# A change to a kernel

A Trainium2 kernel in raw Bass. Each change is traced through the code before it is run; then its result is given, and at the end why.

## The inputs

From the reference program:

~~~python
D_MODEL = 2048
BATCH = 1
SEQ = 256
DEPTH = 1
EPS = 1e-6
CONV_A_WIDTH = D_MODEL
CONV_A_K = 3
SSM_EXPAND = 2
SSM_D_INNER = SSM_EXPAND * D_MODEL
SSM_HEAD_DIM = 64
SSM_HEADS = SSM_D_INNER // SSM_HEAD_DIM
SSM_GROUPS = 8
SSM_STATE = 128
SSM_CONV_K = 4
SSM_CONV_DIM = SSM_D_INNER + 2 * SSM_GROUPS * SSM_STATE
SSM_CHUNK = 128
SSM_NORM_GROUP = SSM_D_INNER // SSM_GROUPS
D_FF = -(-(8 * D_MODEL) // (3 * 256)) * 256
OFF_GATE_A = 0
OFF_GATE_B = D_MODEL
OFF_A = 2 * D_MODEL
OFF_Z = OFF_A + 3 * CONV_A_WIDTH
OFF_XBC = OFF_Z + SSM_D_INNER
OFF_DT = OFF_XBC + SSM_CONV_DIM
IN_COLS = OFF_DT + SSM_HEADS
kernel_name = "hybrid_shortconv_ssd_gated_block"
_drawn_inputs = setup_inputs
def setup_inputs(seed: int = 0) -> dict:
    key = jax.random.key(seed)
    ks = jax.random.split(key, 20)
    L, D = DEPTH, D_MODEL
    f32 = jnp.float32
    def nrm(k, shape, fan_in):
        return jax.random.normal(k, shape, f32) * (fan_in ** -0.5)
    def gain(k, shape):
        return 1.0 + 0.02 * jax.random.normal(k, shape, f32)
    dt0 = jnp.exp(jax.random.uniform(ks[7], (L, SSM_HEADS), f32) * (np.log(0.1) - np.log(0.001)) + np.log(0.001))
    dt_bias = dt0 + jnp.log(-jnp.expm1(-dt0))
    a_log = jnp.log(jax.random.uniform(ks[8], (L, SSM_HEADS), f32, 1.0, 16.0))
    return {
        "x": jax.random.normal(ks[0], (BATCH, SEQ, D), f32),
        "norm_mix_g": gain(ks[1], (L, D)),
        "w_in": nrm(ks[2], (L, D, IN_COLS), D),
        "conv_a_w": nrm(ks[3], (L, CONV_A_K, CONV_A_WIDTH), CONV_A_K),
        "w_out_a": nrm(ks[4], (L, CONV_A_WIDTH, D), CONV_A_WIDTH),
        "ssm_conv_w": nrm(ks[5], (L, SSM_CONV_K, SSM_CONV_DIM), SSM_CONV_K),
        "ssm_conv_b": 0.02 * jax.random.normal(ks[6], (L, SSM_CONV_DIM), f32),
        "dt_bias": dt_bias,
        "a_log": a_log,
        "d_skip": gain(ks[9], (L, SSM_HEADS)),
        "ssm_norm_g": gain(ks[10], (L, SSM_D_INNER)),
        "w_out_ssm": nrm(ks[11], (L, SSM_D_INNER, D), SSM_D_INNER),
        "w_o": nrm(ks[12], (L, D, D), D),
        "norm_ffn_g": gain(ks[13], (L, D)),
        "w_ffn_gate": nrm(ks[14], (L, D, D_FF), D),
        "w_ffn_up": nrm(ks[15], (L, D, D_FF), D),
        "w_ffn_down": nrm(ks[16], (L, D_FF, D), D_FF),
        "norm_final_g": gain(ks[17], (D,)),
    }
def setup_inputs(seed=0):
    import zlib
    import numpy as np
    out = dict(_drawn_inputs(seed))
    spreads = {}
    factors = {'ssm_conv_b': 4.327,
     'd_skip': 7.763,
     'ssm_norm_g': 5.948,
     'norm_ffn_g': 4.508,
     'norm_final_g': 2.825}
    for name, (base, spread) in spreads.items():
        noise = np.random.default_rng([zlib.crc32(name.encode()), seed]).standard_normal(out[name].shape)
        drawn = base * np.exp(spread * noise) if base else spread * noise
        out[name] = __import__('jax').numpy.asarray(drawn.astype(out[name].dtype))
    for name, factor in factors.items():
        out[name] = (out[name] * factor).astype(out[name].dtype)
    return out
~~~

## The kernel

This version passes the check below. Parts that the changes do not touch are left out, as marked.

~~~python
import concourse.bass as bass
from concourse import mybir
from contextlib import ExitStack
import numpy as np
FP32 = mybir.dt.float32
FP32R = mybir.dt.float32r
ALU = mybir.AluOpType
ACT = mybir.ActivationFunctionType
P = 128
D_MODEL = 2048
SEQ = 256
EPS = 1e-6
D_INNER = 2 * D_MODEL
HEAD_DIM = 64
HEADS = D_INNER // HEAD_DIM
# ... lines 16 to 18 left out
CONV_DIM = D_INNER + 2 * GROUPS * STATE
CONV_K = 4
CONV_A_K = 3
D_FF = -(-(8 * D_MODEL) // (3 * 256)) * 256
# ... lines 23 to 26 left out
OFF_XBC = OFF_Z + D_INNER
OFF_DT = OFF_XBC + CONV_DIM
COLS = 512
TILES = COLS // P
KP = 2
SLOTS = 4
CHUNKS = SEQ // P
KD = D_MODEL // P
KF = D_FF // P
NP_D = KD // KP
NP_I = 2 * KD // KP
# ... lines 38 to 43 stand in the diff
PC_MIX_G = PC_CONV_B + CONV_TILES
PC_CONV_A = PC_MIX_G + KD
PC_SSM_G = PC_CONV_A + CONV_A_K * KD
PC_FFN_G = PC_SSM_G + 2 * KD
PC_ALL = PC_FFN_G + KD
PC_TABLES = -(-PC_ALL // P)
# ... lines 50 to 55 left out
N_F = N_O + BLK_D * NP_D
N_DN = N_F + BLK_F * 2 * NP_D
N_END = N_DN + BLK_D * NP_F
def hybrid_block_kernel(nc, x, norm_mix_g, w_in, conv_a_w, w_out_a, ssm_conv_w, ssm_conv_b, dt_bias,
# ... lines 60 to 62 left out
    with ctx:
# ... lines 64 to 72 left out
        Q, R, CO, W = 80, 168, 184, 189
        params = at("params", CO, [P, PC_ALL])
        ident = at("ident", CO + 1.5, [P, P])
        upto = at("upto", CO + 2, [P, P])
        after = at("after", CO + 2.5, [P, P], FP32R)
        after_f = at("after_f", CO + 3, [P, P])
        row_part = at("row_part", CO + 4.5, [P, CHUNKS, BLK_D])
        zero = at("zero", CO + 4.75, [P, 1])
        root = at("root", CO + 4.75 + 1 / 16, [P, 1])
        row_sum = at("row_sum", CO + 3.5, [P, CHUNKS])
        row_ms = at("row_ms", CO + 3.5 + 1 / 16, [P, CHUNKS])
        row_rms = at("row_rms", CO + 3.5 + 2 / 16, [P, CHUNKS])
        row_rstd = at("row_rstd", CO + 3.5 + 3 / 16, [P, CHUNKS])
# ... lines 86 to 91 left out
        par_rows = at("par_rows", Q + 32, [P, PC_TABLES, P])
        dtw_raw = at("dtw_raw", Q + 34, [P, KD, HEADS])
# ... lines 94 to 98 left out
        bias_b = at("bias_b", Q + 52, [P, HEADS])
        alog_b = at("alog_b", Q + 52.25, [P, HEADS])
# ... lines 101 to 105 left out
        S = Q + 64
# ... lines 107 to 120 left out
        skip_b = at("skip_b", S + 38.25, [P, HEADS])
# ... lines 122 to 137 left out
        h_tok = at("h_tok", R, [P, CHUNKS, D_MODEL])
        x_res = at("x_res", Q, [P, CHUNKS, D_MODEL])
        junk = at("junk", W + 8, [P, COLS])
        ff = at("ff", Q, [P, KF, 2, SEQ], FP32R)
        final_b = at("final_b", W + 10, [P, D_MODEL])
        y_out = at("y_out", 48, [P, CHUNKS, D_MODEL])
        ps = ctx.enter_context(nc.psum_tensor("ps", [P, 8, 512], FP32))
        def sem(name):
            return ctx.enter_context(nc.semaphore(name))
        weights_landed = [sem(f"weights_landed{s}") for s in range(SLOTS)]
        weights_hi, weights_split, weights_used = sem("weights_hi"), sem("weights_split"), sem("weights_used")
        x_landed = [sem(f"x_landed{c}") for c in range(CHUNKS)]
        x2_landed = sem("x2_landed")
        rows_landed, heads_landed, dtw_landed = sem("rows_landed"), sem("heads_landed"), sem("dtw_landed")
        final_landed, out_stored = sem("final_landed"), sem("out_stored")
        masks_set, masks_ready, after_ready, pads_zero = sem("masks_set"), sem("masks_ready"), sem("after_ready"), sem("pads_zero")
        params_t, params_ready = sem("params_t"), sem("params_ready")
        nrm_sum, nrm_ms, nrm_rms, nrm_rstd = sem("nrm_sum"), sem("nrm_ms"), sem("nrm_rms"), sem("nrm_rstd")
        nrm_scaled, nrm_t, nrm_hi, nrm_lo = sem("nrm_scaled"), sem("nrm_t"), sem("nrm_hi"), sem("nrm_lo")
        root_ready, zero_set = sem("root_ready"), sem("zero_set")
        dtw_hi_ok, dtw_ready, dt_sums, dt_half_kept, dt_cols_kept, dt_raw = (
            sem("dtw_hi_ok"), sem("dtw_ready"), sem("dt_sums"), sem("dt_half_kept"), sem("dt_cols_kept"), sem("dt_raw"))
        dt_step, dt_exp, heads_exp = sem("dt_step"), sem("dt_exp"), sem("heads_exp")
        cs_ready, decays_ready = sem("cs_ready"), sem("decays_ready")
        acc_copied = sem("acc_copied")
        conv_first, conv_taps, conv_act = sem("conv_first"), sem("conv_taps"), sem("conv_act")
        b_t, b_kept, c_kept, cb_ready, cb_kept = sem("b_t"), sem("b_kept"), sem("c_kept"), sem("cb_ready"), sem("cb_kept")
        now_kept = sem("now_kept")
        z_kept, x_t, xprep = sem("z_kept"), sem("x_t"), sem("xprep")
        seg_in, seg_ready, seg_exp, mix_ready = sem("seg_in"), sem("seg_ready"), sem("seg_exp"), sem("mix_ready")
        y_first, y_second, state_kept, y_sum = sem("y_first"), sem("y_second"), sem("state_kept"), sem("y_sum")
        g_sq, g_ms, g_rms, g_scaled = sem("g_sq"), sem("g_ms"), sem("g_rms"), sem("g_scaled")
        yz_t, yz_hi, yz_lo = sem("yz_t"), sem("yz_hi"), sem("yz_lo")
        g_rstd = sem("g_rstd")
        gate_done, mb_done = sem("gate_done"), sem("mb_done")
        ac_kept, ch_done, a_first, a_taps = sem("ac_kept"), sem("ch_done"), sem("a_first"), sem("a_taps")
        ch_t, a_pre_kept, b_tok_kept, a_b_t = sem("ch_t"), sem("a_pre_kept"), sem("b_tok_kept"), sem("a_b_t")
        a_done, a_hi, a_lo = sem("a_done"), sem("a_hi"), sem("a_lo")
        val_part, val_done, val_t, out_hi, out_lo = (
            sem("val_part"), sem("val_done"), sem("val_t"), sem("out_hi"), sem("out_lo"))
# ... lines 178 to 183 stand in the diff
            return ps[:, b:b + 2, :].rearrange("p b (m t) -> p (b m) t", t=SEQ)
        def per_head(ap):
            return ap.unsqueeze(2).to_broadcast([P, HEADS_G, HEAD_DIM])
        def heads_of(ap):
# ... lines 188 to 194 left out
        parameter_loads, at_row = [], 0
        for r in rows:
            done = 0
            while done < r.shape[0]:
                n = min(r.shape[0] - done, P - at_row % P)
                parameter_loads.append((par_rows[at_row % P:at_row % P + n, at_row // P, :], r[done:done + n, :]))
# ... lines 201 to 203 left out
        def _(sp):
            def load(n, c, w, row0, col):
                s = c % SLOTS
                sp.dma_start(raw[s][:, :, :],
                             w[row0:row0 + KP * P, bass.ds(col, COLS)].rearrange("(k p) n -> p k n", p=P))\
# ... lines 209 to 222 stand in the diff
                           OFF_XBC + D_INNER + GROUPS * STATE + i * COLS)
            with sp.Fori(0, GROUPS) as g:
                load_block(N_G + g * (2 * NP_D), w_in[0], NP_D, OFF_XBC + g * COLS)
                load_block(N_G + g * (2 * NP_D) + NP_D, w_in[0], NP_D, OFF_Z + g * COLS)
            with sp.Fori(1, BLK_D + 1) as i:
                n = (N_OS - (NP_D + NP_I)) + i * (NP_D + NP_I)
                load_block(n, w_in[0], NP_D, (OFF_GATE_B - COLS) + i * COLS)
# ... lines 230 to 237 left out
            sp.wait_ge(weights_used, N_O)
            for c in range(CHUNKS):
                sp.dma_start(x_res[:, c, :], x_v[:, c, :]).then_inc(x2_landed, 16)
            sp.dma_start(final_b[:, :], norm_final_g.partition_broadcast(P)).then_inc(final_landed, 16)
            with sp.Fori(1, BLK_D) as i:
                load_block(N_O + i * NP_D, w_o[0], NP_D, i * COLS)
            with sp.Fori(0, BLK_F) as i:
                load_block(N_F + i * (2 * NP_D), w_ffn_gate[0], NP_D, i * COLS)
                load_block(N_F + i * (2 * NP_D) + NP_D, w_ffn_up[0], NP_D, i * COLS)
            with sp.Fori(0, BLK_D // 2) as i:
                for c in range(2 * NP_F):
                    sp.wait_ge(weights_split, N_DN + i * (2 * NP_F) + c - (SLOTS - 1))
# ... lines 250 to 256 stand in the diff
        def _(pool):
            nc.gpsimd.memset(zero[:, :], 0.0).then_inc(zero_set, 1)
            nc.gpsimd.memset(ident[:, :], 0.0).then_inc(masks_set, 1)
# ... lines 260 to 263 left out
            nc.gpsimd.affine_select(out=ident[:, :], in_=ident[:, :], compare_op=ALU.not_equal, fill=1.0,
# ... lines 265 to 267 left out
            nc.gpsimd.affine_select(out=after_f[:, :], in_=after_f[:, :], compare_op=ALU.is_gt, fill=0.0,
                                    base=0, pattern=[[-1, P]], channel_multiplier=1).then_inc(masks_ready, 1)
            pool.wait_ge(weights_used, N_A)
# ... lines 271 to 280 stand in the diff
                if not (isinstance(n, int) and n < SLOTS):
                    act.wait_ge(weights_used, n - (SLOTS - 1))
                nc.scalar.activation(w_hi[s][:, :, :], raw[s][:, :, :], ACT.Copy).then_inc(weights_hi, 1)
            def stream(n0, pieces, steps):
                for c in range(pieces):
                    hi(n0 + c, c)
                    for f in steps.get(c, []):
                        f()
            def both(a, b):
                return {k: a.get(k, []) + b.get(k, []) for k in sorted(set(a) | set(b))}
            act.wait_ge(zero_set, 1)
            nc.scalar.activation(root[:, :], zero[:, :], ACT.Sqrt).then_inc(root_ready, 1)
            for c in range(CHUNKS):
# ... lines 294 to 313 stand in the diff
                act.wait_ge(heads_landed, 48)
                nc.scalar.activation(anow_b[:, :], alog_b[:, :], ACT.Exp).then_inc(heads_exp, 1)
            def keep_dt_half():
                act.wait_ge(dt_sums, 1)
                nc.scalar.activation(dt_half[:, :], ps[0:HEADS, 7, SEQ:2 * SEQ], ACT.Copy).then_inc(dt_half_kept, 1)
# ... lines 319 to 321 left out
            def decays():
                act.wait_ge(cs_ready, 1)
                nc.scalar.activation(dec_end[:, :], ps[:, 7, 0:HEADS], ACT.Exp).then_inc(decays_ready, 1)
                nc.scalar.activation(dec_in[:, :], ps[:, 7, HEADS:2 * HEADS], ACT.Exp).then_inc(decays_ready, 1)
# ... lines 326 to 335 left out
            def conv_first_tap(q, tile):
                def f():
# ... lines 338 to 342 left out
                    for m in range(TILES):
                        nc.scalar.activation(
                            x_conv[:, m, :], x_pre[:, m, CONV_K - 1:CONV_K - 1 + SEQ], ACT.Identity,
                            scale=params[:, bass.ds(tile + (PC_CONV_W + (CONV_K - 1) * CONV_TILES + m), 1)],
                            bias=params[:, bass.ds(tile + (PC_CONV_B + m), 1)]).then_inc(conv_first, 1)
                return f
            def conv_silu(q, dst):
                def f():
# ... lines 351 to 353 left out
                    nc.scalar.activation(dst[:, :, :], x_conv[:, :, :], ACT.Silu).then_inc(conv_act, 1)
                return f
            def keep_b(i):
                def f():
                    act.wait_ge(b_t, i + 1)
                    nc.scalar.activation(b_first[:, TILES * i:TILES * (i + 1), :].rearrange("p g n -> p (g n)"),
                                         ps[:, 6, :], ACT.Copy).then_inc(b_kept, 1)
                return f
            def keep_c(i):
                def f():
                    act.wait_ge(conv_act, 2 * i + 2)
                    nc.scalar.activation(c_last[:, TILES * i:TILES * (i + 1), :], c_feat[:, :, P:2 * P],
                                         ACT.Copy).then_inc(c_kept, 1)
# ... lines 367 to 373 left out
            for i in range(2):
                n = N_BC + 2 * i * NP_D
                steps = {9: [copy_block(2 * i, n + NP_D, 0)],
# ... lines 377 to 383 stand in the diff
                stream(n, 2 * NP_D, steps)
            def now(g):
                def f():
# ... lines 387 to 390 left out
                    nc.scalar.activation(b_now[:, :], b_first[:, bass.ds(g, 1), :].rearrange("p a n -> p (a n)"),
                                         ACT.Copy).then_inc(now_kept, 1)
                    nc.scalar.activation(c_now[:, :], c_last[:, bass.ds(g, 1), :].rearrange("p a n -> p (a n)"),
                                         ACT.Copy).then_inc(now_kept, 1)
# ... lines 395 to 410 left out
            def keep_state(g):
                def f():
# ... lines 413 to 415 left out
                    nc.scalar.activation(state_sb[:, :], ps[:, 6, :], ACT.Copy).then_inc(state_kept, 1)
                return f
            def group_squares(g):
                def f():
                    for c in range(CHUNKS):
                        act.wait_ge(y_sum, 6 * g + 6)
                        nc.scalar.activation(z_act[:, c, :], y[:, c, :], ACT.Square,
                                             accum_out=grp_sum[:, c:c + 1]).then_inc(g_sq, 1)
# ... lines 424 to 484 left out
            def a_first_tap(i, first):
                def f():
# ... lines 487 to 496 left out
                    for m in range(TILES):
                        nc.scalar.activation(
                            a_conv[:, m, :], a_pre[:, m, CONV_A_K - 1:CONV_A_K - 1 + SEQ], ACT.Copy,
                            scale=params[:, bass.ds(TILES * i + (PC_CONV_A + (CONV_A_K - 1) * KD + m), 1)])\
# ... lines 501 to 529 left out
            def h_squares(c):
                def f():
                    for t in range(CHUNKS):
                        act.wait_ge(h_sum, 2 * c + t + 1)
                        if not (isinstance(c, int) and c == 0 and t == 0):
                            act.wait_ge(h_sq, 2 * c + t)
                        nc.scalar.activation(junk[:, :], h_tok[:, t, bass.ds(c * COLS, COLS)], ACT.Square,
                                             accum_out=row_part[:, t, bass.ds(c, 1)]).then_inc(h_sq, 1)
                return f
            def keep_h_hi(c):
                def f():
                    for m in range(TILES):
                        act.wait_ge(h_t, 2 * c + m // 2 + 1)
                        nc.scalar.activation(
                            normed[:, bass.ds(TILES * c + m, 1), 0, :].rearrange("p a t -> p (a t)"),
                            ps[:, 6 + m // 2, (m % 2) * SEQ:(m % 2 + 1) * SEQ], ACT.Copy,
                            scale=params[:, bass.ds(TILES * c + (PC_FFN_G + m), 1)]).then_inc(h_hi, 1)
# ... lines 547 to 552 left out
            def h_root():
                act.wait_ge(h_ms, 1)
                nc.scalar.activation(row_rms[:, :], row_ms[:, :], ACT.Sqrt).then_inc(h_rms, 1)
            def f_own(i, first=False):
                n = N_F + i * (2 * NP_D)
                freed = (BLK_D, val_part) if first else (i + BLK_D, val_done)
                return {10: [gate(ACT.Silu, n + NP_D, *freed, scale=row_rstd)]}
            stream(N_F, 2 * NP_D, both(both(o_last(BLK_D - 1), {8: [h_root]}), f_own(0, True)))
            with act.Fori(0, BLK_F - 1) as i:
                stream((N_F + 2 * NP_D) + i * (2 * NP_D), 2 * NP_D,
                       both({5: [keep_hi(ff, i, i + BLK_D)]}, f_own(i + 1)))
# ... lines 564 to 585 stand in the diff
                s = c % SLOTS
                dve.wait_ge(weights_hi, n + 1)
                nc.vector.tensor_tensor(w_lo[s][:, :, :], raw[s][:, :, :], w_hi[s][:, :, :].bitcast(FP32),
                                        ALU.subtract).then_inc(weights_split, 1)
            def stream(n0, pieces, steps):
                for c in range(pieces):
                    lo(n0 + c, c)
                    for f in steps.get(c, []):
                        f()
            def both(a, b):
                return {k: a.get(k, []) + b.get(k, []) for k in sorted(set(a) | set(b))}
            dve.wait_ge(masks_ready, 3)
            nc.vector.tensor_copy(after[:, :], after_f[:, :]).then_inc(after_ready, 1)
            for c in range(CHUNKS):
# ... lines 600 to 613 stand in the diff
                    dve.wait_ge(nrm_hi, 2 * b + 2)
                    for j in range(2):
                        t = 2 * b + j
                        nc.vector.scalar_tensor_tensor(
                            out=normed[:, t, 1, :], in0=ps[:, b, j * SEQ:(j + 1) * SEQ],
# ... lines 619 to 626 stand in the diff
                                        ALU.subtract).then_inc(dtw_ready, 1)
            def keep_dt_cols():
                dve.wait_ge(dt_half_kept, 1)
                nc.vector.tensor_tensor(dt_cols[:, :], ps[0:HEADS, 7, 0:SEQ], dt_half[:, :], ALU.add)\
# ... lines 631 to 641 left out
            def dt_argument():
                dve.wait_ge(dt_raw, 1)
                dve.wait_ge(heads_landed, 48)
# ... lines 645 to 670 left out
            def conv_tap(q, tile, j):
                def f():
                    before = 12 * q + 4 * (CONV_K - 2 - j)
                    for m in range(TILES):
# ... lines 675 to 678 left out
                        nc.vector.scalar_tensor_tensor(
                            out=x_conv[:, m, :], in0=x_pre[:, m, j:j + SEQ],
                            scalar=params[:, bass.ds(tile + (PC_CONV_W + j * CONV_TILES + m), 1)],
                            in1=x_conv[:, m, :], op0=ALU.mult, op1=ALU.add).then_inc(conv_taps, 1)
                return f
            def keep_cb(i):
                def f():
                    dve.wait_ge(cb_ready, i + 1)
                    for c in range(CHUNKS):
                        nc.vector.tensor_tensor(cb[:, TILES * i:TILES * (i + 1), c, :],
                                                ps[:, 6 + c, :].rearrange("p (g l) -> p g l", l=P),
                                                upto[:, :].unsqueeze(1).to_broadcast([P, TILES, P]), ALU.mult)\
# ... lines 691 to 693 left out
            def conv_steps(q, tile, s):
                return {s: [conv_tap(q, tile, 2)], s + 1: [conv_tap(q, tile, 1)], s + 2: [conv_tap(q, tile, 0)]}
            def c_steps(i):
                return both(conv_steps(2 * i + 1, C_TILE + TILES * i, 2), {9: [keep_cb(i)]})
# ... lines 698 to 704 stand in the diff
                stream(N_BC + 2 * i * NP_D, 2 * NP_D, steps)
            def seg_input(g, b):
                c, h = b // 2, HEADS_G * g + 4 * (b % 2)
                def f():
# ... lines 709 to 718 left out
            def seg_mix(g, b):
                def f():
                    dve.wait_ge(seg_exp, 4 * g + b + 1)
                    nc.vector.tensor_tensor(
                        mix[:, b, :, :], mix[:, b, :, :],
                        cb[:, bass.ds(g, 1), b // 2, :].to_broadcast([P, 4, P]), ALU.mult).then_inc(mix_ready, 1)
# ... lines 725 to 860 left out
            def oa_value(i, first):
                def f():
# ... lines 863 to 869 left out
                    nc.vector.tensor_tensor(val[:, :, :], val[:, :, :], merged_b[:, :, bass.ds(COLS * i, COLS)],
                                            ALU.add).then_inc(val_done, 1)
# ... lines 872 to 878 left out
            def sum_h(c):
                def f():
                    dve.wait_ge(weights_used, N_O + NP_D + c * NP_D)
                    dve.wait_ge(x2_landed, 16 * CHUNKS)
                    bank = 2 * (c % 2) if isinstance(c, int) else None
                    for t in range(CHUNKS):
                        nc.vector.tensor_tensor(h_tok[:, t, bass.ds(c * COLS, COLS)], ps[:, bank + t, :],
                                                x_res[:, t, bass.ds(c * COLS, COLS)], ALU.add).then_inc(h_sum, 1)
                return f
            def keep_h_lo(c):
                def f():
                    for m in range(TILES):
                        dve.wait_ge(h_hi, 4 * c + 2 * (m // 2) + 2)
                        nc.vector.scalar_tensor_tensor(
                            out=normed[:, TILES * c + m, 1, :],
                            in0=ps[:, 6 + m // 2, (m % 2) * SEQ:(m % 2 + 1) * SEQ],
                            scalar=params[:, PC_FFN_G + TILES * c + m:PC_FFN_G + TILES * c + m + 1],
                            in1=normed[:, TILES * c + m, 0, :].bitcast(FP32),
                            op0=ALU.mult, op1=ALU.subtract).then_inc(h_lo, 1)
                return f
            def o_last(c):
                return {2: [sum_h(c)], 5: [keep_h_lo(c)]}
# ... lines 901 to 915 stand in the diff
                    dve.wait_ge(gate_done, i + (2 * BLK_D + 1))
                    dve.wait_ge(val_t, i + BLK_D)
                    for t in range(CHUNKS):
                        ins = nc.vector.scalar_tensor_tensor(
                            out=val[:, t, :], in0=ps[:, 2 + t, :], scalar=row_rstd[:, t:t + 1],
                            in1=gate_val[:, t, :], op0=ALU.mult, op1=ALU.mult)
                    ins.then_inc(val_done, 1)
                return f
            def f_last(i):
                return {2: [f_value(i)], 5: [keep_lo(ff, i, i + BLK_D)]}
            stream(N_F, 2 * NP_D, both(o_last(BLK_D - 1), {7: [lambda: mean_square(h_sq, 2 * BLK_D, 0)],
                                                           8: [lambda: reciprocal_root(0)]}))
            with dve.Fori(0, BLK_F - 1) as i:
                stream((N_F + 2 * NP_D) + i * (2 * NP_D), 2 * NP_D, f_last(i))
            def sum_down(c):
# ... lines 931 to 957 stand in the diff
                def f():
                    s = c % SLOTS
                    for m in range(TILES):
                        out_m = ps[:, bank + m // 2, (m % 2) * SEQ:(m % 2 + 1) * SEQ]
                        for kk in range(KP):
                            k = c * KP + kk - k0
                            hi_w = w_hi[s][:, kk, m * P:(m + 1) * P]
                            lo_w = w_lo[s][:, kk, m * P:(m + 1) * P]
                            nc.tensor.matmul(out_m, hi_w, src[:, k, 0, :], start=(k == 0 and m % 2 == 0), stop=False,
                                             skip_group_check=True)
                            nc.tensor.matmul(out_m, hi_w, src[:, k, 1, :], start=False, stop=False,
                                             skip_group_check=True)
                            last = nc.tensor.matmul(out_m, lo_w, src[:, k, 0, :], start=False, stop=(k == k_all - 1),
# ... lines 971 to 980 stand in the diff
                            hi_a = src[:, k, 0, t * P:(t + 1) * P]
                            lo_a = src[:, k, 1, t * P:(t + 1) * P]
                            nc.tensor.matmul(out_t, hi_a, w_hi[s][:, kk, :], start=(k == 0), stop=False)
                            nc.tensor.matmul(out_t, hi_a, w_lo[s][:, kk, :], start=False, stop=False)
                            last = nc.tensor.matmul(out_t, lo_a, w_hi[s][:, kk, :], start=False, stop=(k == k_all - 1))
                    return last
                return f
            def stream(n0, products, steps):
                for c, multiply in enumerate(products):
                    for f in steps.get(c, []):
                        f()
                    pe.wait_ge(weights_split, n0 + c + 1)
                    multiply().then_inc(weights_used, 1)
            def both(a, b):
                return {k: a.get(k, []) + b.get(k, []) for k in sorted(set(a) | set(b))}
            def feature_block(src, bank, pieces, c0=0):
                return [features(src, c0 * KP, bank, c0 + c, pieces * KP) for c in range(pieces)]
            def token_block(src, bank, pieces, c0=0):
                return [(lambda c=c: tokens(src, c * KP, bank, c0 + c, pieces * KP)()) for c in range(pieces)]
# ... lines 1000 to 1010 stand in the diff
                    pe.wait_ge(params_ready, 1)
                for b in range(KD // 2 if c else KD // 2 - 1):
                    for j in range(2):
                        for cc in ([c] if b < 7 else range(CHUNKS)):
                            t = 2 * b + j
                            last = nc.tensor.transpose(ps[:, b, j * SEQ + cc * P:j * SEQ + (cc + 1) * P],
# ... lines 1017 to 1022 stand in the diff
                    nc.tensor.matmul(ps[0:HEADS, 7, :], dtw_hi[:, k, :], normed[:, k, :, :].rearrange("p a t -> p (a t)"),
                                     start=(k == 0), stop=False)
                    last = nc.tensor.matmul(ps[0:HEADS, 7, 0:SEQ], dtw_lo[:, k, :], normed[:, k, 0, :],
                                            start=False, stop=(k == KD - 1))
                last.then_inc(dt_sums, 1)
            def transpose_dt():
                pe.wait_ge(dt_cols_kept, 1)
                for c in range(CHUNKS):
                    last = nc.tensor.transpose(ps[:, 6, c * HEADS:(c + 1) * HEADS], dt_cols[:, c * P:(c + 1) * P],
                                               ident[0:HEADS, 0:HEADS])
                last.then_inc(dt_raw, 1)
# ... lines 1034 to 1038 left out
            def transpose_b(i):
                def f():
                    pe.wait_ge(conv_act, 2 * i + 1)
                    pe.wait_ge(*((cb_kept, 2) if i else (dt_step, 1)))
                    for m in range(TILES):
                        last = nc.tensor.transpose(ps[:, 6, m * P:(m + 1) * P], b_feat[:, m, 0:P], ident[:, :])
                    last.then_inc(b_t, 1)
                return f
            def multiply_cb(i):
                def f():
# ... lines 1049 to 1051 left out
                    for c in range(CHUNKS):
                        for m in range(TILES):
                            last = nc.tensor.matmul(ps[:, 6 + c, m * P:(m + 1) * P], b_feat[:, m, c * P:(c + 1) * P],
                                                    c_feat[:, m, c * P:(c + 1) * P], start=True, stop=True)
                    last.then_inc(cb_ready, 1)
                return f
            for i in range(2):
                steps = {15: [transpose_b(i)]}
                if i == 0:
                    steps |= {c: [wait(nrm_lo, max(4, 2 * c + 2))] for c in range(8)}
                    steps |= {8: [project_dt], 11: [transpose_dt]}
                else:
                    steps |= {0: [wait(acc_copied, 1)], 1: [running_sums], 7: [multiply_cb(0)], 8: [wait(acc_copied, 2)]}
                stream(N_BC + 2 * i * NP_D,
                       feature_block(normed, 0, NP_D) + feature_block(normed, 4, NP_D, NP_D), steps)
            def segment(g, b):
                def f():
# ... lines 1069 to 1078 left out
            def transpose_x(g):
                def f():
# ... lines 1081 to 1085 left out
                    for c in range(CHUNKS):
                        for m in range(TILES):
                            last = nc.tensor.transpose(ps[:, 6 + c, m * P:(m + 1) * P],
                                                       x_conv[:, m, c * P:(c + 1) * P], ident[:, :])
                        last.then_inc(x_t, 1)
                return f
            def own_products(c):
                for h in range(HEADS_G):
                    last = nc.tensor.matmul(ps[:, 7, h * HEAD_DIM:(h + 1) * HEAD_DIM], mix[:, 2 * c + h // 4, h % 4, :],
# ... lines 1095 to 1112 left out
            def transpose_yz(g):
                def f():
                    pe.wait_ge(g_scaled, 2 * g + 2)
                    for b in range(2):
                        for j in range(2):
                            for c in range(CHUNKS):
                                m = 2 * b + j
                                last = nc.tensor.transpose(ps[:, 6 + b, j * SEQ + c * P:j * SEQ + (c + 1) * P],
# ... lines 1121 to 1123 left out
            def own_steps(g):
                steps = {3 + 3 * b: [segment(g, b)] for b in range(4)}
# ... lines 1126 to 1133 left out
            def transpose_value(v, src, bank, ready, first, freed, done, steps_free=1):
                def f():
# ... lines 1136 to 1138 left out
                    for m in range(TILES):
                        for c in range(CHUNKS):
                            last = nc.tensor.transpose(
# ... lines 1142 to 1178 left out
            stream(N_OA + 2 * NP_D, oa_products, {0: [wait(gate_done, BLK_D + 1)],
                                                  3: [wait(b_tok_kept, BLK_D), transpose_out(0, True)],
                                                  8: [wait(val_part, 1)]})
            with pe.Fori(0, BLK_D - 2) as i:
                stream((N_OA + 4 * NP_D) + i * (2 * NP_D), oa_products,
                       {0: [wait(gate_done, i + (BLK_D + 2))], 3: [transpose_out(i + 1)], 8: [wait(val_part, i + 2)]})
            def transpose_h(c):
                def f():
# ... lines 1187 to 1189 left out
                    for b in range(2):
                        for j in range(2):
                            for t in range(CHUNKS):
                                col = c * COLS + (2 * b + j) * P
                                last = nc.tensor.transpose(ps[:, 6 + b, j * SEQ + t * P:j * SEQ + (t + 1) * P],
                                                           h_tok[:, t, col:col + P], ident[:, :])
                        last.then_inc(h_t, 1)
                return f
            for c in range(BLK_D):
                steps = ({0: [wait(gate_done, 2 * BLK_D)], 3: [transpose_out(BLK_D - 1)], 6: [wait(out_lo, BLK_D)]},
                         {0: [wait(val_part, BLK_D)], 3: [transpose_h(0)]},
                         {3: [transpose_h(1)]},
                         {0: [wait(h_sum, 4)], 3: [transpose_h(2)]})[c]
                stream(N_O + c * NP_D, token_block(merged, 2 * (c % 2), NP_D), steps)
            f_products = token_block(normed, 0, NP_D) + token_block(normed, 2, NP_D, NP_D)
            stream(N_F, f_products, {0: [wait(h_sum, 6), wait(h_lo, 12)], 3: [transpose_h(3)], 6: [wait(h_lo, 16)]})
            with pe.Fori(0, BLK_F - 1) as i:
                stream((N_F + 2 * NP_D) + i * (2 * NP_D), f_products,
                       {0: [wait(gate_done, i + (2 * BLK_D + 1))], 3: [transpose_out(i + BLK_D)],
                        8: [wait(val_done, i + (BLK_D + 1))]})
            n_val = BLK_D + BLK_F
            for i in range(BLK_D // 2):
                products = token_block(ff, 0, NP_F) + token_block(ff, 2, NP_F, NP_F)
                if i == 0:
                    steps = {0: [wait(gate_done, BLK_D + n_val)], 3: [transpose_out(n_val - 1)],
# ... lines 1215 to 1221 stand in the diff
def kernel(**inputs):
    import numpy as _np
    import concourse.bacc as _bacc
    from concourse import mybir as _mybir
# ... lines 1226 to 1238 left out
~~~

## The check

Each version is built for the chip and then run in the instruction-level simulator with its race detector on. The run must end, and the outputs must be finite and agree with the reference within bounds. A version can fail by a data race, a semaphore race, a deadlock, NaN or inf, wrong values, a read of memory that it has not written, or a refusal by the build. The simulator fills memory that was never written with NaN and refuses most reads of bytes that still belong to an earlier tile. The race detector takes semaphore waits and drains, with what follows from them, as order. Queue order serves between TensorE's matmuls and transposes, except in the row-tile case below; on another engine it does not order a compute instruction's write after an earlier compute instruction's read, whatever the distance. It also counts as data races, when nothing orders them, two engines on one PSUM bank and 32-partition quadrant, reads included; two matmuls from different row tiles of one tiling mode into one bank and quadrant; and two Pool instructions in which different Q7 cores both read or both write the same 16 partitions, the cores being counted from each operand's start partition. A wait on an engine's compute instruction covers its earlier compute instructions. Most reads of SBUF or PSUM bytes last written under another tensor's name are refused, padding included.

## Change 1, to the kernel above

~~~diff
--- before.py
+++ after.py
@@ -38,6 +38,7 @@
 NP_F = KF // KP
 BLK_D = D_MODEL // COLS
 BLK_F = D_FF // COLS
+DVE_COLS = 5 * D_MODEL // 8
 CONV_TILES = CONV_DIM // P
 PC_CONV_W = 0
 PC_CONV_B = PC_CONV_W + CONV_K * CONV_TILES
@@ -178,6 +179,7 @@
         h_sum, h_sq, h_t, h_hi, h_lo = sem("h_sum"), sem("h_sq"), sem("h_t"), sem("h_hi"), sem("h_lo")
         h_part, h_ms, h_rms, h_rstd = sem("h_part"), sem("h_ms"), sem("h_rms"), sem("h_rstd")
         d_summed, d_sq, d_gained = sem("d_summed"), sem("d_sq"), sem("d_gained")
+        d_last = sem("d_last")
         fin_ready = [sem(f"fin_ready{c}") for c in range(CHUNKS)]
         block = ctx.enter_context(nc.Block())
         def blk2(b):
@@ -209,14 +211,21 @@
                   .then_inc(weights_landed[s], 16)
             def load_block(n0, w, pieces, col, row_first=0, first=False):
                 for c in range(pieces):
+                    if first and c == SLOTS:
+                        load_dt()
                     if not (first and c < SLOTS):
                         sp.wait_ge(weights_split, n0 + c - (SLOTS - 1))
                     load(n0 + c, c, w, (row_first + c) * KP * P, col)
             x_v = x[0].rearrange("(c p) d -> p c d", p=P)
             for c in range(CHUNKS):
                 sp.dma_start(x_tok[:, c, :], x_v[:, c, :]).then_inc(x_landed[c], 16)
-            sp.dma_start(dtw_raw[:, :, :], w_in[0][:, OFF_DT:OFF_DT + HEADS].rearrange("(k p) n -> p k n", p=P))\
-              .then_inc(dtw_landed, 16)
+            for dst, src in parameter_loads:
+                sp.dma_start(dst, src).then_inc(rows_landed, 16)
+            def load_dt():
+                sp.dma_start(dtw_raw[:, :, :], w_in[0][:, OFF_DT:OFF_DT + HEADS].rearrange("(k p) n -> p k n", p=P))\
+                  .then_inc(dtw_landed, 16)
+                for dst, src in ((bias_b, dt_bias), (alog_b, a_log), (skip_b, d_skip)):
+                    sp.dma_start(dst[:, :], src[0].partition_broadcast(P)).then_inc(heads_landed, 16)
             for i in range(2):
                 load_block(N_BC + 2 * i * NP_D, w_in[0], NP_D, OFF_XBC + D_INNER + i * COLS, first=(i == 0))
                 load_block(N_BC + (2 * i + 1) * NP_D, w_in[0], NP_D,
@@ -250,7 +259,7 @@
                     load(None, c, w_ffn_down[0], (c % NP_F) * KP * P, (2 * i + c // NP_F) * COLS)
             out_v = out[0].rearrange("(c p) d -> p c d", p=P)
             for c in range(CHUNKS):
-                sp.wait_ge(fin_ready[c], 1)
+                sp.wait_ge(fin_ready[c], 2)
                 sp.dma_start(out_v[:, c, :], y_out[:, c, :]).then_inc(out_stored, 16)
             sp.wait_ge(out_stored, 16 * CHUNKS)
         @block.gpsimd
@@ -271,10 +280,6 @@
             nc.gpsimd.memset(a_pre[:, :, 0:CONV_A_K - 1], 0.0).then_inc(pads_zero, 1)
         @block.scalar
         def _(act):
-            for dst, src in parameter_loads:
-                act.dma_start(dst, src).then_inc(rows_landed, 16)
-            for dst, src in ((bias_b, dt_bias), (alog_b, a_log), (skip_b, d_skip)):
-                act.dma_start(dst[:, :], src[0].partition_broadcast(P)).then_inc(heads_landed, 16)
             def hi(n, c):
                 s = c % SLOTS
                 act.wait_ge(weights_landed[s], (n - s) * (16 // SLOTS) + 16)
@@ -294,20 +299,17 @@
                 act.wait_ge(x_landed[c], 16)
                 nc.scalar.activation(x_nrm[:, c, :], x_tok[:, c, :], ACT.Square, accum_out=row_sum[:, c:c + 1])\
                     .then_inc(nrm_sum, 1)
-            for c in range(CHUNKS):
                 act.wait_ge(nrm_ms, c + 1)
                 nc.scalar.activation(row_rms[:, c:c + 1], row_ms[:, c:c + 1], ACT.Sqrt).then_inc(nrm_rms, 1)
-            act.wait_ge(params_ready, 1)
             def norm_hi(b):
                 def f():
+                    act.wait_ge(params_ready, 1)
                     act.wait_ge(nrm_t, b + 1)
                     for j in range(2):
                         t = 2 * b + j
                         nc.scalar.activation(normed[:, t, 0, :], ps[:, b, j * SEQ:(j + 1) * SEQ], ACT.Copy,
                                              scale=params[:, PC_MIX_G + t:PC_MIX_G + t + 1]).then_inc(nrm_hi, 1)
                 return f
-            norm_hi(0)()
-            norm_hi(1)()
             def dt_weights():
                 act.wait_ge(dtw_landed, 16)
                 nc.scalar.activation(dtw_hi[:, :, :], dtw_raw[:, :, :], ACT.Copy).then_inc(dtw_hi_ok, 1)
@@ -377,7 +379,7 @@
                          10: [conv_first_tap(2 * i, B_TILE + TILES * i)],
                          13: [conv_silu(2 * i, b_feat)]}
                 if i == 0:
-                    steps |= {c: [norm_hi(c + 2)] for c in range(6)}
+                    steps |= {c: [norm_hi(0), norm_hi(1)] if c == 0 else [norm_hi(c + 1)] for c in range(7)}
                     steps = both(steps, {6: [dt_weights], 10: [keep_dt_half], 14: [dt_exponential]})
                 else:
                     steps = both(steps, both(c_steps(0), {3: [decays]}))
@@ -564,22 +566,26 @@
             def d_squares(c):
                 def f():
                     for t in range(CHUNKS):
-                        act.wait_ge(d_summed, 2 * c + t + 1)
-                        act.wait_ge(h_sq, 2 * BLK_D)
-                        if c or t:
-                            act.wait_ge(d_sq, 2 * c + t)
-                        nc.scalar.activation(junk[:, :], h_tok[:, t, c * COLS:(c + 1) * COLS], ACT.Square,
-                                             accum_out=row_part[:, t, c:c + 1]).then_inc(d_sq, 1)
-                return f
+                        square_h(c, t)
+                return f
+            def square_h(c, t):
+                act.wait_ge(d_summed, 2 * c + t + 1)
+                act.wait_ge(h_sq, 2 * BLK_D)
+                if c or t:
+                    act.wait_ge(d_sq, 2 * c + t)
+                nc.scalar.activation(junk[:, :], h_tok[:, t, c * COLS:(c + 1) * COLS], ACT.Square,
+                                     accum_out=row_part[:, t, c:c + 1]).then_inc(d_sq, 1)
             stream(N_DN, 2 * NP_F, {5: [keep_hi(ff, BLK_F - 1, BLK_D + BLK_F - 1)], NP_F + 3: [d_squares(0)]})
             stream(N_DN + 2 * NP_F, 2 * NP_F, {3: [d_squares(1)], NP_F + 3: [d_squares(2)]})
             nc.scalar.activation(root[:, :], zero[:, :], ACT.Sqrt)
-            d_squares(3)()
-            act.wait_ge(h_ms, 2)
-            nc.scalar.activation(row_rms[:, :], row_ms[:, :], ACT.Sqrt).then_inc(h_rms, 1)
-            act.wait_ge(h_rstd, 2)
-            act.wait_ge(d_gained, 2 * BLK_D)
-            nc.scalar.activation(y_out[:, 1, :], y_out[:, 1, :], ACT.Copy, scale=row_rstd[:, 1:2]).then_inc(fin_ready[1], 1)
+            for t in range(CHUNKS):
+                square_h(BLK_D - 1, t)
+                act.wait_ge(h_ms, t + 2)
+                nc.scalar.activation(row_rms[:, t:t + 1], row_ms[:, t:t + 1], ACT.Sqrt).then_inc(h_rms, 1)
+                act.wait_ge(h_rstd, t + 2)
+                act.wait_ge(d_gained, 2 * (BLK_D - 1) + t + 1)
+                nc.scalar.activation(y_out[:, t, DVE_COLS:], y_out[:, t, DVE_COLS:], ACT.Copy, scale=row_rstd[:, t:t + 1])\
+                    .then_inc(fin_ready[t], 1)
         @block.vector
         def _(dve):
             def lo(n, c):
@@ -600,14 +606,14 @@
                 dve.wait_ge(nrm_sum, c + 1)
                 nc.vector.tensor_scalar(row_ms[:, c:c + 1], row_sum[:, c:c + 1], 1.0 / D_MODEL, EPS, ALU.mult, ALU.add)\
                     .then_inc(nrm_ms, 1)
-            for c in range(CHUNKS):
                 dve.wait_ge(nrm_rms, c + 1)
                 nc.vector.reciprocal(row_rstd[:, c:c + 1], row_rms[:, c:c + 1]).then_inc(nrm_rstd, 1)
                 dve.wait_ge(nrm_rstd, c + 1)
                 nc.vector.tensor_scalar(x_nrm[:, c, :], x_tok[:, c, :], row_rstd[:, c:c + 1], None, ALU.mult)\
                     .then_inc(nrm_scaled, 1)
-            dve.wait_ge(params_t, 1)
-            nc.vector.tensor_copy(params[:, :], ps[:, 7, 0:PC_ALL]).then_inc(params_ready, 1)
+                if c == 0:
+                    dve.wait_ge(params_t, 1)
+                    nc.vector.tensor_copy(params[:, :], ps[:, 7, 0:PC_ALL]).then_inc(params_ready, 1)
             dve.wait_ge(params_ready, 1)
             def norm_lo(b):
                 def f():
@@ -619,8 +625,6 @@
                             scalar=params[:, PC_MIX_G + t:PC_MIX_G + t + 1], in1=normed[:, t, 0, :].bitcast(FP32),
                             op0=ALU.mult, op1=ALU.subtract).then_inc(nrm_lo, 1)
                 return f
-            norm_lo(0)()
-            norm_lo(1)()
             def dt_weights():
                 dve.wait_ge(dtw_hi_ok, 1)
                 nc.vector.tensor_tensor(dtw_lo[:, :, :], dtw_raw[:, :, :], dtw_hi[:, :, :].bitcast(FP32),
@@ -698,7 +702,8 @@
             for i in range(2):
                 steps = conv_steps(2 * i, B_TILE + TILES * i, 10)
                 if i == 0:
-                    steps = both(steps, {c: [norm_lo(c + 2)] for c in range(6)})
+                    steps = both(steps, {c: [norm_lo(0), norm_lo(1)] if c == 0 else [norm_lo(c + 1)]
+                                         for c in range(7)})
                     steps = both(steps, {6: [dt_weights], 10: [keep_dt_cols], 13: [dt_argument], 15: [dt_rest]})
                 else:
                     steps = both(steps, c_steps(0))
@@ -901,15 +906,16 @@
             stream(N_O, NP_D, oa_last(BLK_D - 1))
             for c in range(BLK_D - 1):
                 stream(N_O + (c + 1) * NP_D, NP_D, o_last(c))
-            def mean_square(sq, n_sq, k):
+            def mean_square(sq, n_sq, k, t0=0, t1=CHUNKS):
                 dve.wait_ge(sq, n_sq)
-                nc.vector.reduce_sum(row_sum[:, :], row_part[:, :, :], axis=mybir.AxisListType.X).then_inc(h_part, 1)
+                nc.vector.reduce_sum(row_sum[:, t0:t1], row_part[:, t0:t1, :], axis=mybir.AxisListType.X)\
+                    .then_inc(h_part, 1)
                 dve.wait_ge(h_part, k + 1)
-                nc.vector.tensor_scalar(row_ms[:, :], row_sum[:, :], 1.0 / D_MODEL, EPS, ALU.mult, ALU.add)\
+                nc.vector.tensor_scalar(row_ms[:, t0:t1], row_sum[:, t0:t1], 1.0 / D_MODEL, EPS, ALU.mult, ALU.add)\
                     .then_inc(h_ms, 1)
-            def reciprocal_root(k):
+            def reciprocal_root(k, t0=0, t1=CHUNKS):
                 dve.wait_ge(h_rms, k + 1)
-                nc.vector.reciprocal(row_rstd[:, :], row_rms[:, :]).then_inc(h_rstd, 1)
+                nc.vector.reciprocal(row_rstd[:, t0:t1], row_rms[:, t0:t1]).then_inc(h_rstd, 1)
             def f_value(i):
                 def f():
                     dve.wait_ge(weights_used, N_F + 2 * NP_D + i * (2 * NP_D))
@@ -931,27 +937,34 @@
                 def f():
                     dve.wait_ge(weights_used, N_DN + (c + 1) * NP_F)
                     for t in range(CHUNKS):
-                        part = h_tok[:, t, c * COLS:(c + 1) * COLS]
-                        nc.vector.tensor_tensor(part, part, ps[:, 2 * (c % 2) + t, :], ALU.add).then_inc(d_summed, 1)
-                return f
+                        add_down(c, t)
+                return f
+            def add_down(c, t):
+                part = h_tok[:, t, c * COLS:(c + 1) * COLS]
+                nc.vector.tensor_tensor(part, part, ps[:, 2 * (c % 2) + t, :], ALU.add).then_inc(d_summed, 1)
             def gain_h(c):
                 def f():
                     dve.wait_ge(final_landed, 16)
                     for t in range(CHUNKS):
-                        dve.wait_ge(d_summed, 2 * c + t + 1)
-                        nc.vector.tensor_tensor(y_out[:, t, c * COLS:(c + 1) * COLS], h_tok[:, t, c * COLS:(c + 1) * COLS],
-                                                final_b[:, c * COLS:(c + 1) * COLS], ALU.mult).then_inc(d_gained, 1)
-                return f
+                        apply_gain(c, t)
+                return f
+            def apply_gain(c, t):
+                dve.wait_ge(d_summed, 2 * c + t + 1)
+                nc.vector.tensor_tensor(y_out[:, t, c * COLS:(c + 1) * COLS], h_tok[:, t, c * COLS:(c + 1) * COLS],
+                                        final_b[:, c * COLS:(c + 1) * COLS], ALU.mult).then_inc(d_gained, 1)
             stream(N_DN, 2 * NP_F, both(f_last(BLK_F - 1), {NP_F + 2: [sum_down(0)], NP_F + 4: [gain_h(0)]}))
             stream(N_DN + 2 * NP_F, 2 * NP_F, {2: [sum_down(1)], 4: [gain_h(1)],
                                                NP_F + 2: [sum_down(2)], NP_F + 4: [gain_h(2)]})
-            sum_down(3)()
-            gain_h(3)()
-            mean_square(d_sq, 2 * BLK_D, 1)
-            reciprocal_root(1)
-            dve.wait_ge(h_rstd, 2)
-            nc.vector.tensor_scalar(y_out[:, 0, :], y_out[:, 0, :], row_rstd[:, 0:1], None, ALU.mult)\
-                .then_inc(fin_ready[0], 1)
+            for t in range(CHUNKS):
+                dve.wait_ge(d_last, t + 1)
+                add_down(BLK_D - 1, t)
+                apply_gain(BLK_D - 1, t)
+                mean_square(d_sq, 2 * (BLK_D - 1) + t + 1, t + 1, t, t + 1)
+                reciprocal_root(t + 1, t, t + 1)
+                dve.wait_ge(h_rstd, t + 2)
+                dve.wait_ge(d_gained, 2 * (BLK_D - 1) + t + 1)
+                nc.vector.tensor_scalar(y_out[:, t, 0:DVE_COLS], y_out[:, t, 0:DVE_COLS], row_rstd[:, t:t + 1], None,
+                                        ALU.mult).then_inc(fin_ready[t], 1)
         @block.tensor
         def _(pe):
             def features(src, k0, bank, c, k_all):
@@ -971,10 +984,10 @@
                                                     skip_group_check=True)
                     return last
                 return f
-            def tokens(src, k0, bank, c, k_all):
+            def tokens(src, k0, bank, c, k_all, tiles=range(CHUNKS)):
                 def f():
                     s = c % SLOTS
-                    for t in range(CHUNKS):
+                    for t in tiles:
                         out_t = ps[:, bank + t, :]
                         for kk in range(KP):
                             k = k0 + kk
@@ -1000,11 +1013,6 @@
             def wait(s, v):
                 return lambda: pe.wait_ge(s, v)
             pe.wait_ge(masks_ready, 3)
-            pe.wait_ge(rows_landed, 16 * len(parameter_loads))
-            for j in range(PC_TABLES):
-                n = min(P, PC_ALL - j * P)
-                last = nc.tensor.transpose(ps[:, 7, j * P:j * P + n], par_rows[0:n, j, :], ident[0:n, 0:n])
-            last.then_inc(params_t, 1)
             for c in range(CHUNKS):
                 pe.wait_ge(nrm_scaled, c + 1)
                 if c == CHUNKS - 1:
@@ -1017,6 +1025,12 @@
                                                        x_nrm[:, cc, t * P:(t + 1) * P], ident[:, :])
                     if c == CHUNKS - 1:
                         last.then_inc(nrm_t, 1)
+                if c == 0:
+                    pe.wait_ge(rows_landed, 16 * len(parameter_loads))
+                    for j in range(PC_TABLES):
+                        n = min(P, PC_ALL - j * P)
+                        last = nc.tensor.transpose(ps[:, 7, j * P:j * P + n], par_rows[0:n, j, :], ident[0:n, 0:n])
+                    last.then_inc(params_t, 1)
             def project_dt():
                 pe.wait_ge(dtw_ready, 1)
                 for k in range(KD):
@@ -1215,7 +1229,13 @@
                              NP_F - 2: [wait(out_lo, n_val)]}
                 else:
                     steps = {0: [wait(d_summed, 2)], NP_F: [wait(d_summed, 4)]}
-                stream(N_DN + i * 2 * NP_F, products, steps)
+                tail = 0 if i == 0 else SLOTS
+                stream(N_DN + i * 2 * NP_F, products[:2 * NP_F - tail], steps)
+            for t in range(CHUNKS):
+                for c in range(2 * NP_F - SLOTS, 2 * NP_F):
+                    pe.wait_ge(weights_split, N_END - 2 * NP_F + c + 1)
+                    last = tokens(ff, (c - NP_F) * KP, 2, c, KF, tiles=[t])()
+                last.then_inc(d_last, 1)
 _INS = ["x", "norm_mix_g", "w_in", "conv_a_w", "w_out_a", "ssm_conv_w", "ssm_conv_b", "dt_bias", "a_log", "d_skip",
         "ssm_norm_g", "w_out_ssm", "w_o", "norm_ffn_g", "w_ffn_gate", "w_ffn_up", "w_ffn_down", "norm_final_g"]
 _OUTS = [((1, SEQ, D_MODEL), "float32")]
~~~

### Trace

1. Hunks in order.
- `DVE_COLS = 5 * D_MODEL // 8` = 1280, a column split of `y_out`.
- New semaphore `d_last`.
- SP: parameter rows go out after the x loads. `load_dt()` (dtw_raw and three head vectors) goes out at c == 4 of the first block.
- SP end: `fin_ready[c]` waited at 2.
- ACT loses its DMAs. The Square and Sqrt loops merge, and `norm_hi(0)`, `norm_hi(1)` move into stream step 0, with the others one step later.
- ACT end: per-t square, root and scale of columns 1280 on.
- DVE start: merged loop, with the params copy after c == 0. The `norm_lo` calls shift likewise.
- DVE: `mean_square` and `reciprocal_root` take column ranges. `add_down` and `apply_gain` are split out, and the end is per t.
- PE: `tokens` takes `tiles`. Parameter transposes follow chunk 0's. The last 4 pieces run per t and increment `d_last`.

2. SP head. Does `load_dt` exist when called? It is a local defined before the `for i in range(2)` loop that calls `load_block(..., first=(i == 0))`, so the closure resolves. At c=4 it runs before `sp.wait_ge(weights_split, 1)`, so nothing blocks it. `rows_landed` still gets 16 per parameter load and PE waits for the full sum. `heads_landed` gets 3 × 16 = 48, which both readers wait for. `dtw_landed` gets 16. All waits are on full totals, so DMA completion order, which the Trainium skill's DMA page says is not guaranteed, does not matter.

3. Could the later DMAs land on bytes in other use? par_rows is at Q+32, 3·128·4 = 1.5 KiB. dtw_raw is at Q+34, 16·64·4 = 4 KiB, ending at Q+38. bias_b and alog_b sit at Q+52 and Q+52.25, skip_b at S+38.25. The old DMAs were also issued with no wait. Their readers' waits are unchanged where printed; skip_b's reader is not printed. No new order requirement appears in the printed lines.

4. Start chain, c=0. ACT squares into `x_nrm[:, 0, :]`, nrm_sum=1, and waits nrm_ms 1. DVE waits nrm_sum 1, writes `row_ms[:, 0:1]`, waits nrm_rms 1; ACT supplies it. DVE reciprocal, nrm_rstd=1, scaled x_nrm, nrm_scaled=1. DVE then waits `params_t` 1. PE passes nrm_scaled 1, transposes chunk 0 into banks 0 to 6 (`KD // 2 - 1` = 7 values), waits rows, transposes 3 tables into bank 7 and increments params_t. Does PE need DVE or ACT past this point? No, so DVE copies bank 7 and params_ready=1.

5. c=1. ACT squares chunk 1 and waits nrm_ms 2; DVE, past the params copy, supplies it. PE waits nrm_scaled 2 and also `pe.wait_ge(params_ready, 1)` before bank 7 is rewritten at b=7 with both chunks. The DVE read of bank 7 is therefore closed. Column 1 of row_sum is written while column 0 may be read: different bytes. PC_ALL = 192+48+16+48+32+16 = 352 ≤ 512, so the last table has 96 rows and fits.

6. Do ACT and DVE agree on the shifted steps? Both do b=0,1 at step 0, and b=c+1 at c=1..6, ending with b=7 at step 6. On ACT `steps |=` touches keys 0..6, while keys 9, 10, 13 already exist; dt_weights is then appended at 6 by `both`. PE piece c waits nrm_lo max(4, 2c+2). c=0: 4, given at DVE step 0. c=3: 8, after b=3 at DVE step 2. c=7: 16, after b=7 at step 6. `hi(6)` waits weights_used 3, whose piece 2 needs nrm_lo 6 from step 1. No cycle. Banks 0 and 1 are overwritten only after 4 nrm_lo increments, which follow ACT's reads through nrm_hi.

7. `hi(0)` now comes before ACT's own wait on params_ready. It waits for its weights, and `norm_hi` itself waits `params_ready` before reading params. The placement of w_hi against x_tok is in omitted lines, though par_rows at Q+32 leaves room for two 16 KiB x buffers from Q. project_dt at PE step 8 writes bank 7 after the nrm_lo 16 wait at step 7, and waits dtw_ready, fed by ACT and DVE step 6.

8. PE tail. D_FF = 5632, KF=44, NP_F=22. The last stream runs products 0..39 and `weights_used` ends at N_END−4. Who waits above that? The last `hi`, n=N_END−1, waits N_END−4: met exactly. `sum_down(2)` waits N_DN+66, below it. The old N_END wait of sum_down(3) is gone. In the tail c=40..43, k0 = 36, 38, 40, 42, slots 0..3, and the split wait reaches N_END. `start` occurred at c=22, `stop` at k=43. Slots are not reused afterwards, so t=1 can read them again.

9. PSUM. Block 3 uses banks 2+t. The NP_F wait on d_summed 4 covers sum_down(1)'s reads of banks 2 and 3. sum_down(2) reads banks 0 and 1. After d_last=1, DVE reads bank 2 while PE writes only bank 3; d_last=2 precedes the bank 3 read. `last` is the final matmul, and the tensor page of the Trainium skill says matmuls complete in program order, so one increment covers the tile.

10. End counters, t=0. d_summed was 6, becomes 7; apply_gain waits 7, d_gained=7. ACT square waits d_summed 7 and d_sq 6, giving d_sq=7. DVE mean_square waits 7, h_part 1→2 and waits k+1=2, h_ms=2. ACT waits 2, h_rms=2; DVE waits 2, h_rstd=2. Both scale after h_rstd 2 and d_gained 7. t=1: values 8, 8, d_sq 8, h_part 3, h_ms 3, h_rms 3, h_rstd 3. Each wait equals its increment. d_sq's seventh increment is (c=3, t=0), so `row_part[:, 0, 0:4]` is complete.

11. Are the small columns safe? ACT writes `row_part[:, 1, 3]` while DVE may read t=0's 16 bytes: disjoint. The write to row_rms is after h_ms 2, which covers DVE's older reciprocal. Old ACT reads of row_rstd precede h_rms 2, which DVE waits for. The `[P,1,4]` to `[P,1]` reduce is a legal SBUF form.

12. y_out. DVE covers 0..1279, ACT 1280..2047, with no shared byte. Block 2's gain (1024..1535) straddles the split, but it is among the first six d_gained increments, covered by the wait at 7 on both engines. `fin_ready[t]` gets one increment from each; SP's wait at 2 needs both. junk reuse is covered by the d_sq waits.

13. Weighing. The riskiest new access is the DVE read of bank 2 beside PE's unfinished tail, closed by `dve.wait_ge(d_last, t + 1)` and the bank split per t. Next is the mixed scaling of y_out, closed by the d_gained wait on both engines. Residual risk lies in the omitted address lines. The forecast is that the version runs to the end with matching values.

Verdict before the run: it passes the check (chance of passing: 91 in 100).

### Result

The version passed the check.

## Why change 1 passed

A near version failed with a data race:

~~~text
PsumBankConflict: PSUM bank conflict (core 0): PE WRITE(ps) and the earlier Activation READ(ps) both use PSUM bank 1, partitions 0-31, and nothing orders them: the earlier instruction is Activation instruction #10 and engine PE is only synchronized with Activation instructions through #8.
Prior Instruction I-1498 : ACT Activation out=[dt.float32r@normed_61_set+1536:[[8192, 128], [1, 256]]] in=[dt.float32@ps_set+768:[[4096, 128], [1, 256]], 0, dt.float32@params_62_set+243:[[352, 128], [1, 1]], 0] func=ActivationFunctionType.Copy  update:S[nrm_hi]++1
[cut]
~~~

From that version to this one:

~~~diff
--- before.py
+++ after.py
@@ -1073,5 +1073,5 @@
                 steps = {15: [transpose_b(i)]}
                 if i == 0:
-                    steps |= {c: [wait(nrm_lo, 2 * c + 2)] for c in range(8)}
+                    steps |= {c: [wait(nrm_lo, max(4, 2 * c + 2))] for c in range(8)}
                     steps |= {8: [project_dt], 11: [transpose_dt]}
                 else:
~~~

The tightest place is the first product of the first block. `features` writes `ps[:, bank + m // 2, ...]` for m = 0 to 3, so piece 0 overwrites banks 0 and 1, which still hold the transposed activations for t = 0 to 3. The checker's stated rule is that two engines on one PSUM bank and 32-partition quadrant must be ordered.

Before the change, ACT and DVE ran `norm_hi(0)`, `norm_hi(1)`, `norm_lo(0)` and `norm_lo(1)` ahead of the stream, so the wait on `weights_split` 1 already covered those reads. Now `hi(n0 + c, c)` and `lo(n0 + c, c)` come first, and that wait covers none of them. Only `wait(nrm_lo, max(4, 2 * c + 2))` does. At c = 0 it asks for 4, the last increment of `norm_lo(1)`, and DVE had waited for `nrm_hi` 4 before that.

The near version asks for 2 there. That proves b = 0 only, meaning ACT through #8. ACT instructions count as root 1, squares and roots 2 to 5, `hi(0)` 6, b = 0 at 7 and 8, b = 1 at 9 and 10. The message names #10, reading `ps` at 768 (bank 1, second half) with params column 243, which is `PC_MIX_G` 240 plus t = 3. PE's write to bank 1 had no order with it.

On a chip. No chip run of this version is shown, and a pass in the simulator leaves that open.

The trace in hindsight. The forecast was right. Step 6 decided it: banks 0 and 1 are overwritten only after 4 `nrm_lo` increments, which follow ACT's reads through `nrm_hi`. It did not note that `weights_split` had given the same cover before the move, and step 13 ranked the `d_last` read as riskiest instead.

Two false steps. Step 5, "while column 0 may be read": ACT waits `nrm_ms` 1 before squaring chunk 1, so that read is over. Step 11, "DVE may read t=0's 16 bytes": ACT waits `h_rstd` 2 before `square_h(3, 1)`, so that read is over too.

Steps 3 and 7 rested partly on left-out addresses; the pass settles them for the simulator only.

To carry over. When PSUM reads move from before a weight stream into its first step, check that the first product's wait covers every bank it writes, since the weight semaphore may no longer cover those reads.
